# A change to a kernel

A Trainium2 kernel in raw Bass. Each change is traced through the code before it is run; then its result is given, and at the end why.

## The inputs

From the reference program:

~~~python
D_MODEL = 1024
BATCH = 1
SEQ = 256
DEPTH = 2
HEAD_DIM = 64
HEADS_PER_GROUP = 8
DILATION_GROUPS = ((128, 1), (512, 4), (2048, 16))
N_GROUPS = len(DILATION_GROUPS)
ATTN_WIDTH = N_GROUPS * HEADS_PER_GROUP * HEAD_DIM
ATTN_OUT_WIDTH = HEADS_PER_GROUP * HEAD_DIM
CONV_CH = D_MODEL
CONV_WIDTH = 31
D_FF = ((8 * D_MODEL // 3 + 255) // 256) * 256
IN_WIDTH = 3 * ATTN_WIDTH + 2 * CONV_CH + 2 * D_MODEL
ROPE_THETA = 10000.0
Q_BLOCK = 128
EPS = 1e-6
NEG = -1e30
RNN_WIDTH = 1024
RNN_BLOCKS = 16
RNN_CONV = 4
LRU_C = 8.0
NSA_HEADS = 16
NSA_KV_HEADS = 4
GQA_REP = NSA_HEADS // NSA_KV_HEADS
CMP_BLOCK = 32
CMP_STRIDE = 16
CMP_HIDDEN = 128
SLC_BLOCK = 64
SLC_TOPK = 4
WINDOW = 256
Q_CHUNK = 64
FORCE_BONUS = 1.0e4
ROPE_THETA_2 = 500000.0
ROPE_DIM = HEAD_DIM // 4
SC_WIDTH = D_MODEL
SC_CONV = 3
D_FF_2 = 2816
FFN_CONV = 3
NEG_2 = -1e30
AB_SPLITS = (RNN_WIDTH, RNN_WIDTH, NSA_HEADS * HEAD_DIM) + (NSA_KV_HEADS * HEAD_DIM,) * 6 + (3 * NSA_HEADS,)
def setup_inputs(seed=0):
    out = dict(first_inputs(seed))
    for name, value in second_inputs(seed + 1).items():
        if name != "x":
            out[name + "_2"] = value
    return out
def setup_inputs(seed=0):
    import zlib
    import numpy as np
    out = dict(_drawn_inputs(seed))
    spreads = {}
    factors = {'ffn1_norm': 2.679,
     'mix_norm': 3.199,
     'q_norm': 8.0,
     'k_norm': 8.0,
     'conv_ln_g': 2.694,
     'ffn2_norm': 3.201,
     'norm_ffn_post_2': 3.105,
     'lru_b_r_2': 8.0,
     'lru_b_i_2': 8.0,
     'cmp_pe_k_2': 45.493,
     'cmp_pe_v_2': 8.0,
     'sc_conv_b_2': 6.031,
     'ffn_conv_b_2': 3.492}
    for name, (base, spread) in spreads.items():
        noise = np.random.default_rng([zlib.crc32(name.encode()), seed]).standard_normal(out[name].shape)
        drawn = base * np.exp(spread * noise) if base else spread * noise
        out[name] = __import__('jax').numpy.asarray(drawn.astype(out[name].dtype))
    for name, factor in factors.items():
        out[name] = (out[name] * factor).astype(out[name].dtype)
    return out
~~~

## The kernel

This version passes the check below. Parts that the changes do not touch are left out, as marked.

~~~python
import math
from contextlib import ExitStack
import numpy as np
import concourse.bass as bass
from concourse import mybir
ALU = mybir.AluOpType
ACT = mybir.ActivationFunctionType
F32 = mybir.dt.float32
F32R = mybir.dt.float32r
X_AXIS = mybir.AxisListType.X
P = 128
D_MODEL = 1024
SEQ = 256
DEPTH = 2
KT = D_MODEL // P
TT = SEQ // P
D_FF = 2816
FT = D_FF // P
HD = 64
GROUPS = 3
GH = 8
GT = GH * HD // P
QT = GROUPS * GT
CONV_TAPS = 31
CONV_PAD = CONV_TAPS // 2
EPS = 1e-6
NEG = -1e30
NSA_HEADS = 16
NSA_KV = 4
NSA_REP = NSA_HEADS // NSA_KV
NSA_TILES = NSA_HEADS * HD // P
RNN_TAPS = 4
SHORT_TAPS = 3
CMP_BLOCK = 32
CMP_STRIDE = 16
N_CMP = (SEQ - CMP_BLOCK) // CMP_STRIDE + 1
HALF_BLOCK = CMP_STRIDE // 2
CMP_ROOM = 32
SCALE = 1.0 / math.sqrt(HD)
MOD_PARTS = 6
RAW = 6
MOD_BUF = 3
SPLIT = 3
TILE = KT * P
TAPS_GLU, TAPS_QK, TAPS_V, TAPS_HEADS = 8, 6, 6, 6
UNIT_GATES = 12
class Count:
    def __init__(self):
        self.count, self.now, self.per, self.before = {}, None, {}, {}
    def next(self, sem, k=1):
        self.count[sem.name] = n = self.count.get(sem.name, 0) + k
        return n if self.now is None else self.now * self.per[sem.name] + n
    def last(self, sem):
        return self.count[sem.name]
    def skip(self, sem, k):
        self.count[sem.name] = self.count.get(sem.name, 0) + k
    def turn(self, i, per):
        self.now, self.per = i, {sem.name: k for sem, k in per}
        self.before = {name: self.count.get(name, 0) for name in self.per}
    def turned(self, number):
        for name, k in self.per.items():
            asked = self.count.get(name, 0) - self.before[name]
            assert asked == k, (name, asked, k)
            self.count[name] = self.before[name] + k * number
        self.now = None
# ... lines 66 to 82 left out
VEC, N_VEC = vector_columns()
TABLES, N_TAB = {}, 0
# ... lines 85 to 93 left out
NORM_TAB = P + 2
def residue_order():
    return np.arange(SEQ).reshape(SEQ // 4, 2, 2).transpose(1, 0, 2).reshape(-1)
def shape_tables():
# ... lines 98 to 121 left out
    t["cos"] = np.tile(np.cos(ang).T, (4, 1))[:, order]
    t["sin"] = np.tile(np.sin(ang).T, (4, 1))[:, order]
# ... lines 124 to 127 left out
    c[:2 * half] = np.tile(np.cos(ang).T, (2, 1))
    s[:2 * half] = np.tile(np.sin(ang).T, (2, 1))
    t["cos16"], t["sin16"] = np.tile(c, (2, 1)), np.tile(s, (2, 1))
# ... lines 131 to 148 left out
def build(nc, x_in, weights, vecs_in, tables_in, bv_in, mod_in, out):
    with ExitStack() as ctx:
        def sb(name, *shape, dt=F32):
            return ctx.enter_context(nc.sbuf_tensor(name, [P, *shape], dt))
        def sem(name):
            return ctx.enter_context(nc.semaphore(name))
# ... lines 155 to 178 left out
        ARENA = 20750
# ... lines 180 to 240 left out
        bank = [ctx.enter_context(nc.psum_tensor(f"bank{i}", [P, 512], F32)) for i in range(8)]
        UP = 4
        def half(b, k):
            return bank[b][:, k * SEQ:(k + 1) * SEQ]
        def two(ap):
            return ap.rearrange("p (a b) -> p a b", a=2)
        def tab(name):
            at, width = TABLES[name]
            return tabs[:, at:at + width]
        def vec(name, l, k=0, width=1):
            at = VEC[name, l] + k
            return vecs[:, at:at + width]
        def rows(ap, n):
            return ap[:, None, :].broadcast_to([P, n, ap.shape[-1]])
        def cols(ap, n):
            return ap[:, :, None].broadcast_to([P, ap.shape[1], n])
# ... lines 257 to 273 left out
        dve_link = sem("dve_result_written")
# ... lines 275 to 281 left out
        x_ready = sem("x_tiles_updated")
        y_pair = sem("mixer_output_pair_taken")
        y_down = sem("ffn_output_bank_taken")
        gate_ready = sem("activated_gate_ready")
        gate_copied = sem("gate_tile_copied")
        gate_convolved = sem("gate_tile_convolved")
        hid_ready = sem("hidden_tile_ready")
        down_full = sem("down_bank_full")
        v_bias_full = sem("v_bias_loaded")
        high_ready = sem("high_part_ready")
        h_high = sem("normed_tile_high_part_ready")
        hm_full = sem("head_mean_in_psum")
        hm_root = sem("head_root_ready")
        head_recip = sem("head_reciprocal_root_ready")
        spread_full = sem("head_roots_spread_in_psum")
        rot_full = sem("rotated_in_psum")
        rot_free = sem("rotation_bank_free")
        qk_ready = sem("q_or_k_pair_ready")
        conv_link = sem("conv_tap_added")
        conv_ready = sem("convolution_ready")
        cmean_full = sem("conv_mean_in_psum")
        centred = sem("conv_centred")
        csq_ready = sem("conv_squares_ready")
        cvar_full = sem("conv_variance_in_psum")
        croot = sem("conv_root_ready")
        cnorm = sem("conv_normed")
        csilu = sem("conv_activated")
        sc_full = sem("scores_in_psum")
        sc_free = sem("scores_taken")
        smax = sem("score_maximum_ready")
        p_ready = sem("probabilities_ready")
        pt_full = sem("probabilities_turned_in_psum")
        pt_ready = sem("probabilities_turned_ready")
# ... lines 315 to 367 left out
        N_TILES = weights.shape[0]
# ... lines 369 to 399 left out
        def _(pe):
            w = Count()
            state = {"tile": 0, "pair": 0, "mod": 0, "release": False}
            owed = [None, None]
            pe.wait_ge(x_loaded, w.next(x_loaded, 32))
            def mm(o, lhs, rhs, start=True, stop=True, sig=None, share=False):
                ins = pe.matmul(o, lhs, rhs, start=start, stop=stop, skip_group_check=share)
                if sig is not None:
                    ins.then_inc(sig, 1)
                elif state["release"]:
                    ins.then_inc(w_used, 1)
                    state["release"] = False
                return ins
            def slot():
                n = state["tile"] % SPLIT
                pe.wait_ge(lo_ready[n], w.next(lo_ready[n]))
                state["tile"] += 1
                return n
            def slot_done():
                assert not state["release"]
                state["release"] = True
# ... lines 421 to 440 left out
            def normed_pair(b):
# ... lines 442 to 449 left out
                for c, n in enumerate(tiles):
# ... lines 451 to 455 left out
                    slot_done()
            def column_pair(each=None, frees="pair", order=range(KT), between=None):
                b = pair_bank(frees)
                if each is h_ready:
                    normed_pair(b)
                    return
                column(half(b, 0), each, order=order)
                if between is not None:
                    between()
                column(half(b, 1), sig=pair_full, order=order)
            def mean_squares():
                for kt in range(KT):
                    pe.wait_ge(sq_ready, w.next(sq_ready))
                    mm(half(6, 0), tab("mean_all"), work[:, kt, :], kt == 0, kt == KT - 1,
                       stat_full if kt == KT - 1 else None)
            def ffn(mod=False):
                def down(j, par, last=False):
                    n = slot()
                    pe.wait_ge(hid_ready, w.next(hid_ready))
                    for m in range(KT):
                        product(half(m // 2, m % 2), n, m, hid_hi[:, par, :], hid_lo[:, par, :],
                                j == 0 and m % 2 == 0, last, down_full if last and m % 2 else None, share=True)
                    slot_done()
                column_pair(h_ready, None)
                if mod:
                    mod_tiles(2)
                column_pair(None, None)
                if mod:
                    mod_cols()
                down(0, 0)
                t0, p0 = state["tile"], state["pair"]
                with pe.Fori(0, (FT - 2) // 2) as i:
                    w.turn(i, [(s, 2) for s in lo_ready] + [(hid_ready, 2)])
                    for s in range(2):
                        column_pair(None, None)
                        down(1, (1 + s) % 2)
                w.turned((FT - 2) // 2)
                state["tile"], state["pair"] = t0 + 3 * (FT - 2), p0 + FT - 2
                down(FT - 1, (FT - 1) % 2, last=True)
            def token_product(o, tok, kt, n, at, first, last, sig=None):
                mm(o, h_hi[:, kt, tok], w_hi[:, n, at], first, False, share=True)
                mm(o, h_lo[:, kt, tok], w_hi[:, n, at], False, False, share=True)
                mm(o, h_hi[:, kt, tok], w_lo[:, n, at], False, last, sig, share=True)
            def token_pair():
                b = pair_bank()
                for c in range(2):
                    n = slot()
                    for tt in range(TT):
                        for k in range(KT // 2):
                            last = c == 1 and k == KT // 2 - 1
                            token_product(bank[b][:, tt * SEQ:(tt + 1) * SEQ], slice(tt * P, (tt + 1) * P),
                                          c * KT // 2 + k, n, slice(k * SEQ, (k + 1) * SEQ),
                                          (c, tt, k) == (0, 0, 0), last, pair_full if last and tt == TT - 1 else None)
                    slot_done()
            def branch_gates():
                b = pair_bank()
                n = slot()
                for tt in range(TT):
                    for kt in range(KT):
                        token_product(bank[b][:, tt * SEQ:tt * SEQ + 3 * NSA_HEADS], slice(tt * P, (tt + 1) * P), kt, n,
                                      slice(kt * P, kt * P + 3 * NSA_HEADS), (tt, kt) == (0, 0), kt == KT - 1,
                                      pair_full if (tt, kt) == (TT - 1, KT - 1) else None)
                slot_done()
            def turn(o, src, sig=None):
                ins = pe.transpose(o, src, tab("identity"))
                if sig is not None:
                    ins.then_inc(sig, 1)
            def first_mixer(l):
                if l == 0:
                    pe.wait_ge(tabs_loaded, w.next(tabs_loaded, 16))
                for m in range(KT):
                    column_pair(h_ready if m == 0 else None)
                    if m == 0:
                        mod_tiles(2)
                    if m == 1:
                        mod_cols()
                def qk_stats(i):
                    k = i % 2
                    pe.wait_ge(owed[k], w.next(owed[k]))
                    owed[k] = None
                    if i >= 1:
                        pe.wait_ge(rot_free, w.next(rot_free))
                    for c in range(2):
                        for qt in range(TT):
                            at = 4 * TT * (i % 2) + (c * TT + qt) * 2
                            mm(bank[2][:, at:at + 2], sq_buf[:, i % 2, c * SEQ + qt * P:c * SEQ + (qt + 1) * P],
                               tab("mean_head")[:, 0:P:HD], sig=hm_full if (c, qt) == (1, TT - 1) else None)
                    mm(bank[7][:, :], tab("rot"), z_buf[:, i % 2, :], sig=rot_full)
                def spread_roots(i):
                    pe.wait_ge(head_recip, w.next(head_recip))
                    if i >= 1:
                        pe.wait_ge(qk_ready, w.next(qk_ready))
                    for c in range(2):
                        for qt in range(TT):
                            for par in range(2):
                                at = (c * TT + qt) * 2 + par
                                mm(bank[6][par * HD:(par + 1) * HD, (c * TT + qt) * P:(c * TT + qt + 1) * P],
                                   head_roots[:, i % 2, at:at + 1].broadcast_to([P, HD]), tab("identity"),
                                   sig=spread_full if (c, qt, par) == (1, TT - 1, 1) else None)
                for i in range(QT):
                    column_pair(between=(lambda: spread_roots(i - 2)) if i >= 2 else None)
                    if i >= 1:
                        qk_stats(i - 1)
                    if i in (QT // 2, QT - 3):
                        mod_tiles(3, 3)
                mod_tiles(2, 3)
                for i in range(QT // 2):
                    token_pair()
                    if i == 0:
                        spread_roots(QT - 2)
                        qk_stats(QT - 1)
                    if i == 1:
                        spread_roots(QT - 1)
                    if i == 2:
                        mod_cols(3)
                pe.wait_ge(qk_ready, w.next(qk_ready))
                w.skip(rot_free, 1)
                def scores(u):
                    hd, qt = u // TT, u % TT
                    p0 = HD * (hd % 2)
                    if u >= 2:
                        pe.wait_ge(smax, w.next(smax))
                    for g in range(GROUPS):
                        k0, k1 = (0, SEQ) if g == 0 else (qt * P, (qt + 1) * P)
                        at = 0 if g == 0 else SEQ + (g - 1) * P
                        mm(bank[u % 2][:, at:at + k1 - k0],
                           qf[p0:p0 + HD, g * GT + hd // 2, qt * P:(qt + 1) * P],
                           kf[p0:p0 + HD, g * GT + hd // 2, k0:k1], sig=sc_full if g == GROUPS - 1 else None)
                def turns(u):
                    pe.wait_ge(p_ready, w.next(p_ready))
# ... lines 586 to 607 left out
                pe.wait_ge(smax, w.next(smax, 2))
                column_pair()
                pe.wait_ge(ytm_ready, w.next(ytm_ready))
                for qt in range(TT):
                    for b in range(GT):
                        turn(bank[2 + qt][:, b * P:(b + 1) * P], y_tm[:, qt, b * P:(b + 1) * P],
                             yt_full if (qt, b) == (TT - 1, GT - 1) else None)
                mod_tiles(2)
                column_pair()
                pe.wait_ge(conv_ready, w.next(conv_ready))
                for kt in range(KT):
                    mm(half(6, 0), tab("mean_all"), conv[:, kt, :], kt == 0, kt == KT - 1,
                       cmean_full if kt == KT - 1 else None)
                mod_tiles(2)
                pe.wait_ge(ya_ready, w.next(ya_ready))
                for i in range(KT // 2):
# ... lines 624 to 630 left out
                    if i == 1:
                        pe.wait_ge(csq_ready, w.next(csq_ready))
                        for kt in range(KT):
                            mm(half(6, 1), tab("mean_all"), work[:, kt, :], kt == 0, kt == KT - 1,
                               cvar_full if kt == KT - 1 else None)
                        mod_tiles(2)
                mod_tiles(2)
                pe.wait_ge(csplit, w.next(csplit, 2))
                column_pair(order=list(range(GT, KT)) + list(range(GT)))
                mod_cols()
                for i in range(1, KT // 2):
                    column_pair(order=list(range(GT, KT)) + list(range(GT)))
                for i in range(KT // 2):
                    column_pair(gmix_ready if i == 0 else None, res_pair)
            def mod_tiles(count, b=7):
                for _ in range(count):
                    n = state["mod"]
                    part, kt = divmod(n, KT)
                    state["mod"] += 1
                    if n == 0:
                        pe.wait_ge(c_ready, w.next(c_ready))
                    if kt == 0 and part:
                        pe.wait_ge(mod_ready, w.next(mod_ready))
                    pe.wait_ge(mod_w_full[n % MOD_BUF], w.next(mod_w_full[n % MOD_BUF], 16))
                    blocks = mod_w[:, n % MOD_BUF, :].rearrange("p (h j c) -> p j h c", h=2, j=4)
                    for j in range(4):
                        rows = slice(j * P // 4, (j + 1) * P // 4)
                        mm(bank[b][rows, 0:2 * P].rearrange("p (h c) -> p h c", h=2), c_act[:, kt, :], blocks[:, j],
                           kt == 0, kt == KT - 1, mod_w_used if j == 3 else None)
                    if kt == KT - 1:
                        pe.wait_ge(mod_w_used, n + 1)
                        pe.sem_inc(mod_row_full, 1)
            def mod_cols(b=7):
                pe.wait_ge(mod_row_taken, w.next(mod_row_taken))
                for h in range(2):
                    mm(bank[b][:, 2 * P + 4 * h:2 * P + 4 * h + 4], mod_rows[:, h * P:(h + 1) * P], tab("pick"),
                       sig=mod_col_full if h else None)
            def recurrent_nsa_mixer():
                column_pair(h_ready)
                mod_tiles(2)
                column_pair()
                mod_cols()
                column_pair()
                column_pair()
                for kind in range(2):
                    for g in range(NSA_KV):
                        mm(half(2 * kind + g // 2, g % 2), tab(f"dup{g % 2}"),
                           zk[:, kind, (g // 2) * SEQ:(g // 2 + 1) * SEQ],
                           sig=kdup_full if g == NSA_KV - 1 else None)
                column_pair()
                column_pair()
                def q_rotated(i):
                    if i >= 2:
                        pe.wait_ge(qrot_free, w.next(qrot_free))
                    mm(bank[6 + i % 2][:, :], tab("rot16"), qn[:, 2 * i:2 * i + 2, :].rearrange("p a b -> p (a b)"),
                       sig=qrot_full)
                def k_rotated(kind):
                    for g in range(NSA_KV):
                        src = zk[:, kind, (g // 2) * SEQ:(g // 2 + 1) * SEQ]
# ... lines 690 to 692 left out
                for i in range(4):
                    column_pair()
                    if i >= 2:
                        q_rotated(i - 2)
                for i in range(2):
                    column_pair()
                    q_rotated(2 + i)
                pe.wait_ge(kcs_ready, w.next(kcs_ready))
                for i in range(4):
                    column_pair()
                    if i == 1:
                        k_rotated(0)
# ... lines 705 to 745 left out
                for i in range(KT // 2):
                    column_pair(yrnn_ready if i == 0 else None)
                def q_half(src, hd, qt):
                    p0 = HD * (hd % 2)
                    return src[p0:p0 + HD, hd // 2, qt * P:(qt + 1) * P]
# ... lines 751 to 808 left out
                    for k in range(4):
                        qt, f = b // 2, (b % 2) * 4 + k
                        turn(bank[b][:, k * P:(k + 1) * P], y2t[:, qt, f * P:(f + 1) * P],
                             yfm_full if k == 3 else None)
                pe.wait_ge(yfm_ready, w.next(yfm_ready))
                for i in range(KT // 2):
                    column_pair(None, y_pair)
            def short_conv_mixer():
                for m in range(KT):
                    column_pair(h_ready if m == 0 else None)
                for i in range(KT // 2):
                    column_pair(None, vc_sum)
                for i in range(KT // 2):
                    column_pair(bgv_ready if i == 0 else None, y_pair)
            for l in range(DEPTH):
                mean_squares()
                if l:
                    mod_tiles(2)
                    mod_cols()
                    mod_tiles(6)
                ffn(l > 0)
                mod_tiles(3)
                mean_squares()
                mod_tiles(3)
                first_mixer(l)
                mod_tiles(3)
                mean_squares()
                mod_tiles(3)
                ffn(True)
                mod_tiles(3)
                mean_squares()
                mod_tiles(3)
            for l in range(DEPTH):
                mean_squares()
                if l == 0:
                    mod_tiles(2)
                    mod_cols()
                    mod_tiles(6)
                recurrent_nsa_mixer() if l == 0 else short_conv_mixer()
                mean_squares()
                mean_squares()
                ffn()
                mean_squares()
            assert state["mod"] == DEPTH * MOD_PARTS * KT
            assert state["tile"] == N_TILES, (state["tile"], N_TILES)
        @block.scalar
        def _(act):
            w = Count()
            state = {"pair": 0, "tile": 0, "split": 0}
            act_f = nc.scalar.activation
            def first_vectors():
                act_f(c_act[:, :, :], cols(vec("c", 0, 0, KT), P // 4), ACT.Silu).then_inc(c_ready, 1)
                act.wait_ge(lam_ready, w.next(lam_ready))
                act_f(tiny[:, 1, :], tiny[:, 0, :], ACT.Exp, scale=-1.0).then_inc(lam_exp, 1)
# ... lines 863 to 870 left out
            def next_pair(tiles=2, wait=True):
                state["tile"] += tiles
                high_parts(state["tile"] + 1)
                if wait:
                    act.wait_ge(pair_full, w.next(pair_full))
                else:
                    w.skip(pair_full, 1)
                b = UP + state["pair"] % 2
                state["pair"] += 1
                return b, pair_free[b - UP]
# ... lines 881 to 887 left out
            def norm(ready, shift):
                squares(x, ready)
                for kt in range(KT):
                    act.wait_ge(scaled, w.next(scaled))
                    act_f(h_hi[:, kt, :], work[:, kt, :], ACT.Identity,
                          bias=shift[:, kt:kt + 1] if shift is not None else 0.0).then_inc(h_high, 1)
                w.skip(h_ready, KT)
            def split_high(raw, ready):
                for i in range(0, KT, 2):
                    act.wait_ge(ready, w.next(ready))
                    act_f(h_hi[:, i:i + 2, :], raw[:, i:i + 2, :], ACT.Copy).then_inc(high_ready, 1)
            def ffn_steps(step):
                t0 = state["tile"]
                high_parts(t0 + 2)
                with act.Fori(0, FT // 2 - 1) as i:
                    w.turn(i, [(pair_full, 2), (gate_convolved, 2 * (step is conv_step)), (w_used, 6)]
                           + [(s, 16) for s in w_full])
                    for j in range(2):
                        step(j, t0 + 3 * j)
                        high_parts(t0 + 3 * j + 5)
                w.turned(FT // 2 - 1)
                state["split"] += 3 * (FT - 4)
                for j in range(FT - 2, FT):
                    step(j % 2, t0 + 3 * j)
                    high_parts(min(t0 + 3 * j + 5, t0 + 3 * FT + 1))
                state["tile"], state["pair"] = t0 + 3 * FT, state["pair"] + FT
            def plain_step(par, t):
                act.wait_ge(pair_full, w.next(pair_full))
                act_f(gate_a[:, par, :], half(UP + par, 0), ACT.Silu).then_inc(gate_ready, 1)
# ... lines 917 to 942 left out
                def head_root(i):
                    act.wait_ge(hm_full, w.next(hm_full))
                    act_f(head_roots[:, i % 2, :], bank[2][:, 4 * TT * (i % 2):4 * TT * (i % 2 + 1)], ACT.Sqrt,
                          bias=tab("eps")).then_inc(hm_root, 1)
# ... lines 947 to 964 left out
                def exponential(u):
                    act_f(probs[:, u % 2, :], scores_s[:, u % 2, :], ACT.Exp, bias=nmax[:, u:u + 1], scale=-1.0,
                          accum_out=rsum[:, u:u + 1]).then_inc(p_ready, 1)
# ... lines 968 to 1099 left out
            def short_conv_mixer():
                for m in range(KT):
                    b, _ = next_pair()
                    act_f(gate_a[:, m % 2, :], half(b, 0), ACT.Copy).then_inc(gate_copied, 1)
                for i in range(KT // 2):
                    next_pair(wait=i == KT // 2 - 1)
                split_high(vconv, vc_sum)
                for i in range(KT // 2):
                    next_pair(wait=False)
# ... lines 1109 to 1136 left out
        def _(dve):
# ... lines 1138 to 1140 left out
            def first_vectors():
                lam = vec("lam", 0, 0, KT)
                v.scalar_tensor_tensor(tiny[:, 0, :], lam, -1.0, lam, ALU.mult, ALU.max).then_inc(lam_ready, 1)
                v.tensor_scalar(tiny[:, 5, :], lam, -1.0, 0.0, ALU.mult, ALU.max).then_inc(dve_link, 1)
                dve.wait_ge(dve_link, w.next(dve_link))
                dve.wait_ge(lam_exp, w.next(lam_exp))
                e, s, q, r = tiny[:, 1, :], tiny[:, 2, :], tiny[:, 3, :], tiny[:, 4, :]
                v.tensor_scalar(s, e, 2.0, None, ALU.add).then_inc(dve_link, 1)
                dve.wait_ge(dve_link, w.next(dve_link))
                v.reciprocal(s, s).then_inc(dve_link, 1)
                dve.wait_ge(dve_link, w.next(dve_link))
                v.tensor_tensor(s, s, e, ALU.mult).then_inc(dve_link, 1)
                dve.wait_ge(dve_link, w.next(dve_link))
                v.tensor_tensor(q, s, s, ALU.mult).then_inc(dve_link, 1)
                dve.wait_ge(dve_link, w.next(dve_link))
                v.tensor_scalar(r, q, 1.0 / 17, None, ALU.mult).then_inc(dve_link, 1)
                dve.wait_ge(dve_link, w.next(dve_link))
                for odd in range(15, 1, -2):
                    v.scalar_tensor_tensor(r, r, 1.0 / odd, q, ALU.add, ALU.mult).then_inc(dve_link, 1)
                    dve.wait_ge(dve_link, w.next(dve_link))
                v.scalar_tensor_tensor(r, r, 1.0, s, ALU.add, ALU.mult).then_inc(dve_link, 1)
                dve.wait_ge(dve_link, w.next(dve_link))
                v.scalar_tensor_tensor(r, r, 2.0, tiny[:, 5, :], ALU.mult, ALU.add).then_inc(dve_link, 1)
                dve.wait_ge(dve_link, w.next(dve_link))
                v.tensor_scalar(decay[:, :], r, -4.0, None, ALU.mult).then_inc(decay_ready, 1)
                v.memset(fpad[:, :, 0:SHORT_TAPS - 1], 0.0).then_inc(dve_link, 1)
                dve.wait_ge(dve_link, w.next(dve_link))
            def low_parts(upto):
                while state["split"] <= min(upto, N_TILES - 1):
                    n = state["split"]
                    dve.wait_ge(hi_ready, w.next(hi_ready))
                    v.tensor_tensor(w_lo[:, n % SPLIT, :], w_raw[:, n % RAW, :],
                                    w_hi[:, n % SPLIT, :].bitcast(F32), ALU.subtract
                                    ).then_inc(lo_ready[n % SPLIT], 1)
                    state["split"] += 1
            def advance(tiles=2):
                state["tile"] += tiles
                low_parts(state["tile"] + 1)
            def next_pair(tiles=2, wait=True):
                advance(tiles)
                if wait:
                    dve.wait_ge(pair_full, w.next(pair_full))
                else:
                    w.skip(pair_full, 1)
                b = UP + state["pair"] % 2
                state["pair"] += 1
                return b, pair_free[b - UP]
            def skip_pairs(n, tiles=2):
                for _ in range(n):
                    next_pair(tiles, False)
            def h_low(kt, shift):
                dve.wait_ge(h_high, w.next(h_high))
                v.scalar_tensor_tensor(h_lo[:, kt, :], work[:, kt, :], shift, h_hi[:, kt, :].bitcast(F32),
                                       ALU.add, ALU.subtract).then_inc(h_ready, 1)
            def norm(gain, shift=None):
                dve.wait_ge(root_ready, w.next(root_ready))
                v.reciprocal(rinv[:, :], rinv[:, :]).then_inc(dve_link, 1)
                dve.wait_ge(dve_link, w.next(dve_link))
                for kt in range(KT):
                    v.scalar_tensor_tensor(work[:, kt, :], x[:, kt, :], gain[:, kt:kt + 1], rinv[:, :],
                                           ALU.mult, ALU.mult).then_inc(scaled, 1)
                for kt in range(KT):
                    h_low(kt, 0.0 if shift is None else shift[:, kt:kt + 1])
            def final_norm(l):
                gain = vec("final_norm", l, 0, KT)
                dve.wait_ge(root_ready, w.next(root_ready))
                v.reciprocal(rinv[:, :], rinv[:, :]).then_inc(dve_link, 1)
                dve.wait_ge(dve_link, w.next(dve_link))
                for kt in range(KT):
                    o = x if l == 0 else work
                    ins = v.scalar_tensor_tensor(o[:, kt, :], x[:, kt, :], gain[:, kt:kt + 1], rinv[:, :],
                                                 ALU.mult, ALU.mult)
                    if l or kt % 2:
                        ins.then_inc(scaled if l else x_ready, 1)
# ... lines 1215 to 1233 left out
            def hidden(par):
                g, b = gate_a[:, par, :], UP + par
                dve.wait_ge(gate_ready, w.next(gate_ready))
                v.tensor_tensor(hid_hi[:, par, :], g, half(b, 1), ALU.mult)
                v.tensor_tensor(g, g, half(b, 1), ALU.mult).then_inc(dve_link, 1)
                dve.wait_ge(dve_link, w.next(dve_link))
                v.tensor_tensor(hid_lo[:, par, :], g, hid_hi[:, par, :].bitcast(F32), ALU.subtract
                                ).then_inc(hid_ready, 1)
# ... lines 1242 to 1245 left out
                    src = fpad[:, par, k:k + SEQ]
                    tap = vecs[:, bass.ds(j * SHORT_TAPS + (at_w + k), 1)]
                    if k == 0:
                        ins = v.tensor_scalar(g, src, tap, vecs[:, bass.ds(j + at_b, 1)], ALU.mult, ALU.add)
                    else:
                        ins = v.scalar_tensor_tensor(g, src, tap, g, ALU.mult, ALU.add)
                    if k < SHORT_TAPS - 1:
                        ins.then_inc(dve_link, 1)
                        dve.wait_ge(dve_link, w.next(dve_link))
                ins.then_inc(gate_convolved, 1)
            def ffn_steps(l=None, mod=False):
                assert state["pair"] % 2 == 0
                t0 = state["tile"]
                links = 2 if l is None else 2 * SHORT_TAPS
                at = None if l is None else (VEC["ffn_conv_w", l], VEC["ffn_conv_b", l])
                low_parts(t0 + 2)
                if mod:
                    mod_copy()
                with dve.Fori(0, FT // 2 - 1) as i:
                    w.turn(i, [(gate_ready, 2), (dve_link, links), (hi_ready, 6), (gate_copied, 2 * (l is not None))])
                    for j in range(2):
                        if at:
                            gate_conv(j, i * 2 + j, *at)
                            low_parts(t0 + 3 * j + 3)
                        hidden(j)
                        low_parts(t0 + 3 * j + 5)
                w.turned(FT // 2 - 1)
                if mod:
                    mod_vector()
                state["split"] += 3 * (FT - 4)
                for j in range(FT - 2, FT):
                    if at:
                        gate_conv(j % 2, j, *at)
                        low_parts(t0 + 3 * j + 3)
                    hidden(j % 2)
                    low_parts(min(t0 + 3 * j + 5, t0 + 3 * FT + 1))
                state["tile"] = t0 + 3 * FT
                w.skip(pair_full, FT)
                state["pair"] += FT
                for b in range(4):
                    dve.wait_ge(down_full, w.next(down_full))
                    if l is None:
                        v.scalar_tensor_tensor(x[:, 2 * b:2 * b + 2, :], two(bank[b][:, :]), 0.5,
                                               x[:, 2 * b:2 * b + 2, :], ALU.mult, ALU.add).then_inc(x_ready, 1)
                    else:
                        v.tensor_copy(y[:, 2 * b:2 * b + 2, :], two(bank[b][:, :])).then_inc(y_down, 1)
            def depthwise(taps, src, dst, weight, bias):
                for m0 in range(0, KT, 2):
                    v.memset(tiny[:, 7, :], 0.0).then_inc(dve_link, 1)
                    dve.wait_ge(dve_link, w.next(dve_link))
                    for k in range(taps):
                        for m in (m0, m0 + 1):
                            if state["conv"] % (2 * taps) >= 2:
# ... lines 1299 to 1310 left out
            def first_mixer(l):
# ... lines 1312 to 1318 left out
                def some_taps(n):
                    for _ in range(n):
                        next(steps, None)
                for m in range(KT):
                    b, free = next_pair(wait=False)
                    dve.wait_ge(gate_ready, w.next(gate_ready))
                    tokens = upad[:, m, CONV_PAD:CONV_PAD + SEQ].rearrange("p (a h l) -> p h a l", h=2, l=2)
                    for r in range(2):
                        at = slice(r * P, (r + 1) * P)
                        ins = v.scalar_tensor_tensor(
                            tokens[:, r], half(b, 0)[:, at].rearrange("p (a l) -> p a l", l=2), vec("b_in", l, m),
                            gate_a[:, m % 2, at].rearrange("p (a l) -> p a l", l=2), ALU.add, ALU.mult)
                    ins.then_inc(free, 1)
                    if m >= 2:
                        some_taps(TAPS_GLU - TAPS_GLU // 2)
                    low_parts(state["tile"] + 2)
                    if m == 0:
                        mod_copy()
                    if m == 2:
                        mod_vector()
                    if m >= 2:
                        some_taps(TAPS_GLU // 2)
                def q_or_k(i):
                    gain, g = "q" if i < QT // 2 else "k", (2 * i % QT) // GT
                    z, t2, root = z_buf[:, i % 2, :], sq_buf[:, i % 2, :], head_roots[:, i % 2, :]
                    dve.wait_ge(hm_root, w.next(hm_root))
                    v.reciprocal(root, root).then_inc(head_recip, 1)
                    if i >= 1:
                        scale_heads(i - 1)
                    low_parts(state["tile"] + 2)
                    dve.wait_ge(rot_full, w.next(rot_full))
                    v.scalar_tensor_tensor(two(t2), two(bank[7][:, :]), vec(gain + "_gain_swapped", l, g),
                                           rows(tab("sin"), 2), ALU.mult, ALU.mult).then_inc(rot_free, 1)
                    v.scalar_tensor_tensor(two(z), two(z), vec(gain + "_gain", l, g), rows(tab("cos"), 2),
                                           ALU.mult, ALU.mult).then_inc(dve_link, 1)
                    dve.wait_ge(dve_link, w.next(dve_link))
                    v.tensor_tensor(z, z, t2, ALU.add).then_inc(dve_link, 1)
                def scale_heads(i):
                    dst, t0 = (qf if i < QT // 2 else kf), 2 * i % QT
                    dve.wait_ge(dve_link, w.next(dve_link))
                    dve.wait_ge(spread_full, w.next(spread_full))
                    v.tensor_tensor(dst[:, t0:t0 + 2, :], two(bank[6][:, :]), two(z_buf[:, i % 2, :]), ALU.mult
                                    ).then_inc(qk_ready, 1)
                w.skip(pair_full, QT)
                state["pair"] += QT
                advance()
                for i in range(QT):
                    advance()
                    q_or_k(i)
                    some_taps(TAPS_QK)
                mod_copy(3)
                dve.wait_ge(v_bias_full, w.next(v_bias_full, 16))
                for i in range(QT // 2):
                    b, free = next_pair(2 if i else 0)
                    v.tensor_tensor(vt[:, :, i * SEQ:(i + 1) * SEQ], two(bank[b][:, :]),
                                    rows(v_bias[:, i * SEQ:(i + 1) * SEQ], TT), ALU.add).then_inc(free, 1)
                    some_taps(TAPS_V - TAPS_V // 2)
                    low_parts(state["tile"] + 2)
                    some_taps(TAPS_V // 2)
                    if i == 1:
                        scale_heads(QT - 1)
                    if i == 4:
                        mod_vector(3)
                for u in range(units):
                    dve.wait_ge(sc_full, w.next(sc_full))
                    qt = u % TT
                    v.tensor_tensor_reduce(scores_s[:, u % 2, :], bank[u % 2][:, :], tab(f"mask{qt}"), -SCALE, -4.0 * NEG,
                                           ALU.add, ALU.min, nmax[:, u:u + 1]).then_inc(smax, 1)
                    if u < UNIT_GATES:
                        advance(1)
                    some_taps(TAPS_HEADS)
                w.skip(pair_full, UNIT_GATES // 2)
                state["pair"] += UNIT_GATES // 2
                next_pair(wait=False)
                dve.wait_ge(o_full, w.next(o_full, units))
                v.reciprocal(rrec[:, 0:units], rsum[:, 0:units]).then_inc(dve_link, 1)
                dve.wait_ge(dve_link, w.next(dve_link))
                for qt in range(TT):
                    share = rrec[:, 0:units].rearrange("p (h t) -> p t h", t=TT)[:, qt]
# ... lines 1398 to 1432 left out
                v.tensor_tensor(h_lo[:, 0:GT, :], work[:, 0:GT, :], h_hi[:, 0:GT, :].bitcast(F32), ALU.subtract
                                ).then_inc(csplit, 1)
                mod_copy()
                for i in range(KT // 2):
                    b, free = next_pair()
# ... lines 1438 to 1448 left out
                    if i == 0:
                        mod_vector()
                split_low(gmix, gmix_ready)
                for i in range(KT // 2):
                    b, _ = next_pair()
                    v.tensor_tensor(x[:, 2 * i:2 * i + 2, :], two(bank[b][:, :]), x[:, 2 * i:2 * i + 2, :], ALU.add
                                    ).then_inc(res_pair, 1)
            def mod_copy(b=7):
                dve.wait_ge(mod_row_full, w.next(mod_row_full))
                v.tensor_copy(mod_rows[:, :], bank[b][:, 0:2 * P]).then_inc(mod_row_taken, 1)
            def mod_vector(b=7):
                l, part = divmod(state["part"], MOD_PARTS)
                state["part"] += 1
                name = {1: "mix_pre", 2: "mix_post", 4: "ffn_pre", 5: "ffn_post"}.get(part)
                o = modv[:, l, part, :]
                dve.wait_ge(mod_col_full, w.next(mod_col_full))
                v.tensor_tensor(o, bank[b][:, 2 * P:2 * P + KT], vec("mod_b", l, part * KT, KT), ALU.add
                                ).then_inc(dve_link if name else mod_ready, 1)
                if name:
                    dve.wait_ge(dve_link, w.next(dve_link))
                    v.scalar_tensor_tensor(o, o, 1.0, vec(name, l, 0, KT), ALU.add, ALU.mult).then_inc(mod_ready, 1)
            def recurrent_nsa_mixer():
# ... lines 1471 to 1473 left out
                def xr_pair(i):
                    b, free = next_pair()
                    v.tensor_copy(xpad[:, 2 * i:2 * i + 2, RNN_TAPS - 1:], two(bank[b][:, :])).then_inc(free, 1)
                mod_copy()
                mod_vector()
                xr_pair(0)
                xr_pair(1)
# ... lines 1481 to 1645 left out
            def short_conv_mixer():
                v.memset(vpad[:, :, 0:SHORT_TAPS - 1], 0.0)
                for m in range(KT):
                    b, free = next_pair(wait=False)
                    dve.wait_ge(gate_copied, w.next(gate_copied))
                    v.tensor_tensor(vpad[:, m, SHORT_TAPS - 1:SHORT_TAPS - 1 + SEQ], gate_a[:, m % 2, :], half(b, 1),
                                    ALU.mult).then_inc(free, 1)
                steps = depthwise(SHORT_TAPS, vpad, vconv, lambda m, k: vec("sc_conv_w", 0, m * SHORT_TAPS + k),
                                  lambda m: vec("sc_conv_b", 0, m))
                next(steps)
                for i in range(KT // 2):
                    b, _ = next_pair()
                    for _ in range(2 * SHORT_TAPS):
                        next(steps, None)
                    v.tensor_tensor(vconv[:, 2 * i:2 * i + 2, :], vconv[:, 2 * i:2 * i + 2, :], two(bank[b][:, :]),
                                    ALU.mult).then_inc(vc_sum, 1)
                split_low(vconv, bgv_ready)
                for i in range(KT // 2):
                    b, _ = next_pair()
                    v.tensor_copy(y[:, 2 * i:2 * i + 2, :], two(bank[b][:, :])).then_inc(y_pair, 1)
            dve.wait_ge(x_loaded, w.next(x_loaded, 32))
            dve.wait_ge(vecs_loaded, w.next(vecs_loaded, 16))
            for l in range(DEPTH):
                norm(vec("ffn1_norm", l, 0, KT))
                if l:
                    mod_copy()
                    mod_vector()
                else:
                    low_parts(2)
                    first_vectors()
                ffn_steps(None, l > 0)
                first_mixer(l)
                norm(vec("ffn2_norm", l, 0, KT))
                ffn_steps(None, True)
                final_norm(l)
            for l in range(DEPTH):
                if l == 0:
                    mod_copy()
                    mod_vector()
                dve.wait_ge(mod_ready, w.next(mod_ready, MOD_PARTS))
                norm(modv[:, l, 1, :], modv[:, l, 0, :])
                if l == 0:
                    recurrent_nsa_mixer()
                else:
                    short_conv_mixer()
                add_normed(modv[:, l, 2, :], x_ready)
                norm(modv[:, l, 4, :], modv[:, l, 3, :])
                ffn_steps(l)
                add_normed(modv[:, l, 5, :], x_ready if l < DEPTH - 1 else out_ready)
def block_tiles(w):
    k, n = w.shape
    return w.reshape(KT, P, n // P, P).transpose(2, 1, 0, 3).reshape(n // P, P, TILE)
def token_tiles(w):
    k, n = w.shape
    return w.reshape(2, KT // 2, P, n // SEQ, SEQ).transpose(3, 0, 2, 1, 4).reshape(2 * n // SEQ, P, TILE)
def weight_tiles(a):
    lots = []
    def add(t):
        lots.append(t.reshape(-1, P, TILE))
    def ffn(gate, up, down):
        g, u = block_tiles(gate), block_tiles(up)
        d = down.reshape(FT, P, TILE)
        add(g[0]), add(u[0])
        for j in range(1, FT):
            add(g[j]), add(u[j]), add(d[j - 1])
        add(d[FT - 1])
# ... lines 1712 to 1765 left out
    def put(name, l, value):
        t[:, VEC[name, l]:VEC[name, l] + value.shape[1]] = value
    def columns(v):
        return v.reshape(-1, P).T
    def taps(w):
        k = w.shape[0]
        return w.reshape(k, -1, P).transpose(2, 1, 0).reshape(P, -1)
# ... lines 1773 to 1804 left out
def kernel(**inputs):
# ... lines 1806 to 1820 left out
    args = [nc.dram_tensor(name, value.shape, F32, kind="ExternalInput").ap() for name, value in arrays.items()]
    out = nc.dram_tensor("out_fm", (P, KT, SEQ), F32, kind="ExternalOutput").ap()
# ... lines 1823 to 1826 left out
~~~

## The check

Each version is built for the chip and then run in the instruction-level simulator with its race detector on. The run must end, and the outputs must be finite and agree with the reference within bounds. A version can fail by a data race, a semaphore race, a deadlock, NaN or inf, wrong values, a read of memory that it has not written, or a refusal by the build. The simulator fills memory that was never written with NaN and refuses most reads of bytes that still belong to an earlier tile.

## Change 1, to the kernel above

~~~diff
--- before.py
+++ after.py
@@ -295,6 +295,7 @@
         head_recip = sem("head_reciprocal_root_ready")
         spread_full = sem("head_roots_spread_in_psum")
         rot_full = sem("rotated_in_psum")
+        z_turned = sem("rotary_sum_ready")
         rot_free = sem("rotation_bank_free")
         qk_ready = sem("q_or_k_pair_ready")
         conv_link = sem("conv_tap_added")
@@ -481,8 +482,10 @@
                     mod_tiles(2)
                 column_pair(None, None)
                 if mod:
+                    mod_tiles(2)
+                down(0, 0)
+                if mod:
                     mod_cols()
-                down(0, 0)
                 t0, p0 = state["tile"], state["pair"]
                 with pe.Fori(0, (FT - 2) // 2) as i:
                     w.turn(i, [(s, 2) for s in lo_ready] + [(hid_ready, 2)])
@@ -525,9 +528,9 @@
                     pe.wait_ge(tabs_loaded, w.next(tabs_loaded, 16))
                 for m in range(KT):
                     column_pair(h_ready if m == 0 else None)
-                    if m == 0:
-                        mod_tiles(2)
-                    if m == 1:
+                    if m < 4:
+                        mod_tiles(1)
+                    if m == 5:
                         mod_cols()
                 def qk_stats(i):
                     k = i % 2
@@ -556,8 +559,10 @@
                     column_pair(between=(lambda: spread_roots(i - 2)) if i >= 2 else None)
                     if i >= 1:
                         qk_stats(i - 1)
-                    if i in (QT // 2, QT - 3):
-                        mod_tiles(3, 3)
+                    if i < KT:
+                        mod_tiles(1, 3)
+                    if i == KT + 1:
+                        mod_cols(3)
                 mod_tiles(2, 3)
                 for i in range(QT // 2):
                     token_pair()
@@ -566,7 +571,9 @@
                         qk_stats(QT - 1)
                     if i == 1:
                         spread_roots(QT - 1)
-                    if i == 2:
+                    if i < 5:
+                        mod_tiles(2 if i == 0 else 1, 3)
+                    else:
                         mod_cols(3)
                 pe.wait_ge(qk_ready, w.next(qk_ready))
                 w.skip(rot_free, 1)
@@ -669,8 +676,9 @@
                 column_pair(h_ready)
                 mod_tiles(2)
                 column_pair()
+                mod_tiles(2)
+                column_pair()
                 mod_cols()
-                column_pair()
                 column_pair()
                 for kind in range(2):
                     for g in range(NSA_KV):
@@ -822,28 +830,20 @@
                     column_pair(bgv_ready if i == 0 else None, y_pair)
             for l in range(DEPTH):
                 mean_squares()
-                if l:
-                    mod_tiles(2)
-                    mod_cols()
-                    mod_tiles(6)
                 ffn(l > 0)
-                mod_tiles(3)
+                mod_tiles(2)
                 mean_squares()
-                mod_tiles(3)
+                mod_tiles(2)
                 first_mixer(l)
-                mod_tiles(3)
+                mod_tiles(2)
                 mean_squares()
-                mod_tiles(3)
+                mod_tiles(2)
                 ffn(True)
-                mod_tiles(3)
+                mod_tiles(2)
                 mean_squares()
-                mod_tiles(3)
+                mod_tiles(2)
             for l in range(DEPTH):
                 mean_squares()
-                if l == 0:
-                    mod_tiles(2)
-                    mod_cols()
-                    mod_tiles(6)
                 recurrent_nsa_mixer() if l == 0 else short_conv_mixer()
                 mean_squares()
                 mean_squares()
@@ -1332,9 +1332,9 @@
                     if m >= 2:
                         some_taps(TAPS_GLU - TAPS_GLU // 2)
                     low_parts(state["tile"] + 2)
-                    if m == 0:
+                    if m == 4:
                         mod_copy()
-                    if m == 2:
+                    if m == 6:
                         mod_vector()
                     if m >= 2:
                         some_taps(TAPS_GLU // 2)
@@ -1352,10 +1352,10 @@
                     v.scalar_tensor_tensor(two(z), two(z), vec(gain + "_gain", l, g), rows(tab("cos"), 2),
                                            ALU.mult, ALU.mult).then_inc(dve_link, 1)
                     dve.wait_ge(dve_link, w.next(dve_link))
-                    v.tensor_tensor(z, z, t2, ALU.add).then_inc(dve_link, 1)
+                    v.tensor_tensor(z, z, t2, ALU.add).then_inc(z_turned, 1)
                 def scale_heads(i):
                     dst, t0 = (qf if i < QT // 2 else kf), 2 * i % QT
-                    dve.wait_ge(dve_link, w.next(dve_link))
+                    dve.wait_ge(z_turned, w.next(z_turned))
                     dve.wait_ge(spread_full, w.next(spread_full))
                     v.tensor_tensor(dst[:, t0:t0 + 2, :], two(bank[6][:, :]), two(z_buf[:, i % 2, :]), ALU.mult
                                     ).then_inc(qk_ready, 1)
@@ -1366,7 +1366,10 @@
                     advance()
                     q_or_k(i)
                     some_taps(TAPS_QK)
-                mod_copy(3)
+                    if i == KT - 1:
+                        mod_copy(3)
+                    if i == KT + 1:
+                        mod_vector(3)
                 dve.wait_ge(v_bias_full, w.next(v_bias_full, 16))
                 for i in range(QT // 2):
                     b, free = next_pair(2 if i else 0)
@@ -1378,7 +1381,8 @@
                     if i == 1:
                         scale_heads(QT - 1)
                     if i == 4:
-                        mod_vector(3)
+                        mod_copy(3)
+                mod_vector(3)
                 for u in range(units):
                     dve.wait_ge(sc_full, w.next(sc_full))
                     qt = u % TT
@@ -1667,10 +1671,7 @@
             dve.wait_ge(vecs_loaded, w.next(vecs_loaded, 16))
             for l in range(DEPTH):
                 norm(vec("ffn1_norm", l, 0, KT))
-                if l:
-                    mod_copy()
-                    mod_vector()
-                else:
+                if l == 0:
                     low_parts(2)
                     first_vectors()
                 ffn_steps(None, l > 0)
@@ -1679,9 +1680,6 @@
                 ffn_steps(None, True)
                 final_norm(l)
             for l in range(DEPTH):
-                if l == 0:
-                    mod_copy()
-                    mod_vector()
                 dve.wait_ge(mod_ready, w.next(mod_ready, MOD_PARTS))
                 norm(modv[:, l, 1, :], modv[:, l, 0, :])
                 if l == 0:
~~~

### Trace

1. Hunks, in order.
- Semaphore `z_turned` is added.
- PE `ffn`: `mod_tiles(2)` (bank 7) is added after the second `column_pair`, and `mod_cols()` moves after `down(0, 0)`.
- PE `first_mixer`, gated part: one mod tile after each of m=0..3, and `mod_cols()` at m=5.
- PE q/k loop: `mod_tiles(1, 3)` for i<8 and `mod_cols(3)` at i=9, both in bank 3.
- PE token loop: 2,1,1,1,1 tiles in bank 3, then `mod_cols(3)` at i=5.
- PE `recurrent_nsa_mixer`: two more tiles after the second pair, and `mod_cols()` after the third.
- PE main: threes become twos, and the blocks of 2+cols+6 are removed.
- DVE `first_mixer`: copy at m=4, vector at m=6; the rotary sum signals `z_turned`; copy/vector(3) at i=7/9; copy(3) at token i=4, and vector(3) after that loop.
- DVE main: the copy/vector calls before `ffn_steps` and before the second loop go.

2. Tile count. The assert asks for 2*6*8 = 96. Layer 0 has 2+2 before the mixer plus 4 inside, so part 0 is 8. The q/k loop gives 8 (part 1). `mod_tiles(2, 3)` plus 2+1+1+1+1 gives 8 (part 2). The four printed `mod_tiles(2)` in the tail give 8 (part 3). Then 2+2 outside and 2+2 in `ffn(True)` give part 4. Then 2+2, and 2+2 in the next layer's `ffn(l > 0)`, give part 5. Layer 1 repeats this, and its last part takes 2+2 outside and 2+2 in `recurrent_nsa_mixer`. That is 12 parts, 96 tiles, each `mod_cols` falling at a part's end. The DVE has 12 copies and 12 vectors too. The assert holds.

3. `z_turned`: does the rotary sum still gate its reader? `v.tensor_tensor(z, z, t2, ALU.add).then_inc(z_turned, 1)` increments once per i, and `scale_heads(i)` waits `w.next(z_turned)` once per i: 12 each per layer. The separate name is needed because `mod_vector(3)` at i=9 uses `dve_link` between the sum and its reader. The wait in `scale_heads` closes it.

4. Gated part of `first_mixer`: does PE `mod_cols` at m=5 hang? It waits for the DVE copy at m=4, which follows consumption of pair 4. PE issued pair 4 and tiles 0..7 earlier. The vector at m=6 needs `mod_col_full`, issued after pair 5. PE then waits `mod_ready` 1 at its first bank-3 tile, after q/k pair 0; the DVE's m=6 needs only earlier PE work. It closes. Bank 7 is next written by `rot` in `qk_stats(0)` at i=1, after that `mod_ready` wait, so the column read is ordered.

5. q/k loop. Part 1 ends at PE i=7. DVE i=7 first runs `q_or_k(7)`, whose root comes from `qk_stats(7)` at PE i=8; PE reaches that without the copy. PE's `mod_cols(3)` at i=9 waits for the DVE copy at i=7. PE's i=9 pair carries `spread_roots(7)`, asking `head_recip` 8 and `qk_ready` 7, both from `q_or_k(7)`. DVE i=9 needs `qk_stats(9)` at PE i=10, past `mod_cols`. No cycle.

6. Token loop. The row is full after PE token pair 4; the DVE copies it at i=4, having consumed pair 4. PE `mod_cols(3)` follows pair 5, and the DVE vector follows consumption of pair 5. Could a later PE write to bank 3 overtake the vector's read? `turns` waits `p_ready`, and the exponential needs scores that the DVE produces after `mod_vector(3)`, whose first operation (part 2 is named `mix_post`) is awaited through `dve_link`. The omitted rest of `turns` is not judged.

7. `ffn(True)` in layer 0, part 4. PE order is now: pair 0, `mod_tiles(2)`, pair 1, `mod_tiles(2)`, `down(0, 0)`, `mod_cols()`. Tiles of part 4 reach 4 before `ffn`, 6 after pair 0 and 8 after pair 1. So `pe.sem_inc(mod_row_full, 1)` for the fifth time comes only after pair 1. Before the change, the part was completed by the `mod_tiles(2)` after pair 0.

8. What does the DVE do meanwhile? `ffn_steps` is unaltered: `low_parts(t0 + 2)`, then `if mod: mod_copy()`, then the Fori. `mod_copy` waits `mod_row_full` at 5; four increments exist and four were consumed, so no earlier increment meets it.

9. What does pair 1 on PE need? A pair uses two weight tiles. `column` is left out, but the Fori says `(s, 2) for s in lo_ready`: six slots per two steps, three per step, one of them `down`'s. `weight_tiles` agrees: g0, u0, then g1, u1, d0. Pair 0 takes t0 and t0+1; pair 1 takes t0+2 and t0+3. `slot()` waits `lo_ready[n]` for each.

10. Is the low part of t0+3 made before `mod_copy`? `low_parts(upto)` runs while `state["split"] <= upto`, so the call with t0+2 stops after t0+2. Could the splits already be further on? The end of `first_mixer` runs `next_pair()` with `low_parts(state["tile"] + 1)`, reaching t0+1; for layer 1's first `ffn`, the preceding `ffn_steps` ends at `t0 + 3 * FT + 1`, the new t0+1. With SPLIT = 3, t0+3 also shares t0's slot. The next call is `low_parts(t0 + 3 * j + 5)` after `hidden(0)`, inside the Fori and behind `mod_copy` on the DVE queue.

11. The cycle: the DVE waits for `mod_row_full` 5; PE raises it after pair 1; pair 1 waits for `lo_ready` of t0+3; only the DVE increments that, after `mod_copy`. The Trainium skill's PSUM page states that the VectorE queue is strict FIFO, so the later subtraction cannot pass. Pair 0 itself proceeds, since `norm` has run `h_low` for all eight tiles.

12. Remaining place: `recurrent_nsa_mixer` has the same shape. The DVE copies before `xr_pair(0)`, while the row now needs PE's second pair. Lines 1471 to 1473 are left out, and the run never gets there.

13. Weighing: tile count, rotary semaphore and bank-3 ordering close. The `ffn(True)` cycle of layer 0 is fixed by program order on both engines, so it holds on every schedule. The forecast is a deadlock between the Vector engine's `mod_copy` and PE's second weight pair.

Verdict before the run: it deadlocks (chance of passing: 4 in 100).

### Result

The version deadlocked.

~~~text
DeadlockException: Deadlock detected!
simulate(): machine quiescent with 42 timeline(s) still parked — deadlock:
  core 0 I-12157: parked on SemWait { wait: SyncWait { sync_type: semaphore, id: 113, ant_name: Some("weight_tiles_used"), wait_mode: sem_ge_reg, wait_value: None, wait_reg: Some("Activation_tmp_12154") }, receive_overhead_ns: 8 }
  core 0 I-15062: parked on SemWait { wait: SyncWait { sync_type: semaphore, id: 181, ant_name: Some("mod_rows_in_psum"), wait_mode: sem_ge_imm, wait_value: Some(5), wait_reg: None }, receive_overhead_ns: 7 }
  core 0 I-17677: parked on SemWait { wait: SyncWait { sync_type: semaphore, id: 111, ant_name: Some("weight_low_part_ready1"), wait_mode: sem_ge_reg, wait_value: None, wait_reg: Some("SP_tmp_69") }, receive_overhead_ns: 0 }
  core 0 I-212: parked on SemWait { wait: SyncWait { sync_type: semaphore, id: 180, ant_name: Some("mod_weight_used"), wait_mode: sem_ge_imm, wait_value: Some(39), wait_reg: None }, receive_overhead_ns: 8 }
  core 0 I-3728: parked on SemWait { wait: SyncWait { sync_type: semaphore, id: 111, ant_name: Some("weight_low_part_ready1"), wait_mode: sem_ge_imm, wait_value: Some(53), wait_reg: None }, receive_overhead_ns: 29 }
[cut]
~~~

## Trying a fix

Step 11 found it. The parked waits for 5 on `mod_rows_in_psum` and 53 on `weight_low_part_ready1` fit its cycle, and 39 on `mod_weight_used` fits 38 tiles done. Part 4 can finish before pair 1, where `mod_copy()` needs no further weight tile.

~~~diff
--- before.py
+++ after.py
@@ -480,8 +480,6 @@
                 column_pair(h_ready, None)
                 if mod:
-                    mod_tiles(2)
+                    mod_tiles(4)
                 column_pair(None, None)
-                if mod:
-                    mod_tiles(2)
                 down(0, 0)
                 if mod:
~~~

Four tiles after pair 0 still make 8 per part and 96 in all, and `mod_copy()` then needs only weights up to t0+1. The Vector loop keeps its `hi_ready` count of 6. The main risk is `recurrent_nsa_mixer`: `mod_cols()` now follows its third pair, whose low parts rest on left-out lines 1471 to 1473. Two pairs are likely handled there, so it should close. Chance of passing: 80 in 100.

The patched version deadlocked.

~~~text
DeadlockException: Deadlock detected!
simulate(): machine quiescent with 42 timeline(s) still parked — deadlock:
  core 0 I-12166: parked on SemWait { wait: SyncWait { sync_type: semaphore, id: 113, ant_name: Some("weight_tiles_used"), wait_mode: sem_ge_reg, wait_value: None, wait_reg: Some("Activation_tmp_12163") }, receive_overhead_ns: 8 }
  core 0 I-12169: parked on DeviceAcquire { device: Engine { engine: Activation, component: WAIT_STAGE }, role: OTHER, parts: DeviceParts { mask: 65535, mode: 0 } }
  core 0 I-15105: parked on SemWait { wait: SyncWait { sync_type: semaphore, id: 109, ant_name: Some("weight_high_parts_ready"), wait_mode: sem_ge_reg, wait_value: None, wait_reg: Some("DVE_tmp_15102") }, receive_overhead_ns: 7 }
  core 0 I-15107: parked on DeviceAcquire { device: Engine { engine: DVE, component: WAIT_STAGE }, role: OTHER, parts: DeviceParts { mask: 65535, mode: 0 } }
[cut]
~~~

### A second try, on top of the first

The first fault is gone: the Vector engine now parks on `weight_high_parts_ready` with a loop register, past `mod_copy()`. A second fault, hidden by it, shows. Activation parks on `weight_tiles_used`; the rest is cut. `slot_done` leaves `release` set, and the next unsignalled `mm` increments `w_used`. Change 1 put `mod_cols()` between `down(0, 0)` and `pe.Fori`. Its h=0 product takes that release, so the body is traced with `release` False and its first `mm` carries no increment. Each turn thus uses 6 tiles but gives 5 increments, while Activation counts `(w_used, 6)`. The repair must enter the loop with the release still owed. `mod_cols()` goes before `down(0, 0)`, where the row is already full. No other printed PE loop has this slip.

~~~diff
--- before.py
+++ after.py
@@ -482,7 +482,7 @@
                     mod_tiles(4)
                 column_pair(None, None)
-                down(0, 0)
                 if mod:
                     mod_cols()
+                down(0, 0)
                 t0, p0 = state["tile"], state["pair"]
                 with pe.Fori(0, (FT - 2) // 2) as i:
~~~

With `down(0, 0)` directly before the loop, its release is still owed at entry, the body's first `mm` carries it, and 6 increments come per turn. `mod_cols()` waits only for `mod_copy()`, which precedes `hidden(0)` and needs no later weight tile. The remaining risk is `recurrent_nsa_mixer`, where lines 1471 to 1473 must let the third pair through before `mod_vector()`; they likely do. Chance of passing: 83 in 100.

The patched version passed the check.

The pass shows that the restored order of `mod_cols()` and `down(0, 0)` closes the second deadlock, with the four tiles kept after pair 0. It cures both faults, though it gives up two parts of the change: tiles after pair 1, and `mod_cols()` behind `down(0, 0)`. The doubt about left-out lines 1471 to 1473 did not come true in the simulator; the patched version was not run on a chip.

## Why change 1 failed

For the first fault, the rule comes from the code: a cycle of waits cannot end. Before the change, 3+3+2 tiles completed the part after pair 0, so `mod_copy()` waited for nothing that lay behind it on VectorE. The Trainium skill's PSUM page makes VectorE's queue strict FIFO, so a chip would hang too (not run).

The second fault has its own rule, also from the code. The `release` flag is a Python value, read and set only while the instructions are traced, and the loop body is traced once. Its value at loop entry decides whether the body's first `mm` carries an increment of `w_used` in every turn. It must therefore be the same at entry as at the end of the body, where `down`'s `slot_done` leaves it True. Before the change, `down(0, 0)` stood last before the loop and set it again after `mod_cols()` had used pair 1's release. That the body's first `mm` has no signal of its own, and where Activation waits for `w_used`, rest on `column`, `product` and `high_parts`, which are left out; the second message and the pass agree with this reading.

The trace in hindsight. The forecast of a deadlock was right. Step 11 decided it, on the counts of steps 7 to 10. Steps 9 and 10 lean on left-out code (`column`, `normed_pair`, part of `first_mixer`), and the runs fit their reading. The trace listed the move of `mod_cols()` behind `down(0, 0)` in steps 1 and 7 but did not follow the `release` flag into the Fori, so the second deadlock went unseen until the first was cured. Step 12 left open whether `recurrent_nsa_mixer` has the first cycle: the patched version keeps its `mod_copy()` before `xr_pair(0)` and its changed tile order, and passes, so no deadlock arises there; the protection likely lies in left-out lines 1471 to 1473. The pass also shows no fault in the doubts closed by steps 3 to 6, in the simulator only.

To carry over. When a producer's tiles are spread over later matmul pairs, check that the engine waiting for the finished row has already issued, ahead of that wait on its in-order queue, everything those pairs need, here the low part of tile t0+3. When a call is moved next to a loop traced once, check also that build-time flags such as `release` have the same value at loop entry as at the end of the body.
